# A change to a kernel

A Trainium2 kernel in raw Bass for eight cores. Each change is traced through the code before it is run; then its result is given, and at the end why.

## The inputs

From the reference program:

~~~python
D_MODEL = 1024
BATCH = 8
SEQ = 2048
DEPTH = 1
N_HEADS = 8
HEAD_DIM = 64
ATTN_WIDTH = N_HEADS * HEAD_DIM
IDX_HEADS = 8
IDX_DIM = 64
TOPK_MAX = 256
Q_BLOCK = 128
POOL_WINDOWS = (2, 4, 8, 16)
POOL_GROUPS = len(POOL_WINDOWS)
POOL_GROUP_DIM = 128
POOL_WIDTH = POOL_GROUPS * POOL_GROUP_DIM
D_FF = 2816
ROPE_THETA = 10000.0
EPS = 1e-6
SPLITS = (ATTN_WIDTH, HEAD_DIM, HEAD_DIM, IDX_HEADS * IDX_DIM, IDX_DIM, IDX_HEADS,
          POOL_WIDTH, D_MODEL, D_MODEL)
D_IN = sum(SPLITS)
SPLIT_POINTS = [int(c) for c in np.cumsum(SPLITS)[:-1]]
def setup_inputs(seed: int = 0) -> dict:
    key = jax.random.key(seed)
    ks = jax.random.split(key, 24)
    L = DEPTH
    f32 = jnp.float32
    def nrm(k, shape, fan_in):
        return jax.random.normal(k, shape, f32) * (fan_in ** -0.5)
    def gain(k, shape):
        return 1.0 + 0.02 * jax.random.normal(k, shape, f32)
    return {
        "x": jax.random.normal(ks[0], (BATCH, SEQ, D_MODEL), f32),
        "positions": jnp.broadcast_to(jnp.arange(SEQ, dtype=jnp.int32), (BATCH, SEQ)),
        "ffn1_norm": gain(ks[1], (L, D_MODEL)),
        "ffn1_w1": nrm(ks[2], (L, D_MODEL, D_FF), D_MODEL),
        "ffn1_w3": nrm(ks[3], (L, D_MODEL, D_FF), D_MODEL),
        "ffn1_w2": nrm(ks[4], (L, D_FF, D_MODEL), D_FF),
        "mix_norm": gain(ks[5], (L, D_MODEL)),
        "w_in": nrm(ks[6], (L, D_MODEL, D_IN), D_MODEL),
        "q_norm": gain(ks[7], (L, HEAD_DIM)),
        "k_norm": gain(ks[8], (L, HEAD_DIM)),
        "pool_w": nrm(ks[9], (L, POOL_GROUPS, POOL_GROUP_DIM, POOL_GROUP_DIM), POOL_GROUP_DIM),
        "pool_b": 0.02 * jax.random.normal(ks[10], (L, POOL_GROUPS, POOL_GROUP_DIM), f32),
        "pool_scale": gain(ks[11], (L, POOL_WIDTH)),
        "proj_attn": nrm(ks[12], (L, ATTN_WIDTH, D_MODEL), ATTN_WIDTH),
        "proj_pool": nrm(ks[13], (L, POOL_WIDTH, D_MODEL), POOL_WIDTH),
        "w_out": nrm(ks[14], (L, D_MODEL, D_MODEL), D_MODEL),
        "ffn2_norm": gain(ks[15], (L, D_MODEL)),
        "ffn2_w1": nrm(ks[16], (L, D_MODEL, D_FF), D_MODEL),
        "ffn2_w3": nrm(ks[17], (L, D_MODEL, D_FF), D_MODEL),
        "ffn2_w2": nrm(ks[18], (L, D_FF, D_MODEL), D_FF),
    }
~~~

## The kernel

This version passes the check below. Parts that the changes do not touch are left out, as marked.

~~~python
import collections
import contextlib
import numpy as np
import concourse.bass as bass
import concourse.mybir as mybir
from concourse.bass_utils import run_bass_kernel_spmd
F32 = mybir.dt.float32
BF16 = mybir.dt.bfloat16
I32 = mybir.dt.int32
ALU = mybir.AluOpType
AF = mybir.ActivationFunctionType
AX = mybir.AxisListType
D = 1024
S_LEN = 2048
NT = 16
NF = 22
EPS = 1e-6
NIT = 16
TOPK = 256
NEG = -1.0e30
PI = float(np.pi)
TWO_PI = 2.0 * PI
C_Q, C_K, C_V, C_QI, C_KI, C_WI, C_U, C_GA, C_GP = 0, 512, 576, 640, 1152, 1216, 1224, 1736, 2760
BLOCKS = [(0, 0), (0, 1), (0, 2), (1, 0), (0, 3), (1, 1), (1, 2), (1, 3)]
BLOCK_OF = {kc: fb for fb, kc in enumerate(BLOCKS)}
FW_SLOTS = 4
MW_SLOTS = 4
RING = (3, 4, 5)
Q_RING = 5
DOWN = [(0, 4), (4, 8), (8, 12), (12, 16), (16, 20), (20, 22)]
MIX_COLS = [1600] + [2048] * 6 + [1536] * 16 + [2048] * 4
MIX_AT = [sum(MIX_COLS[:i]) for i in range(len(MIX_COLS) + 1)]
LOADS = []
# ... lines 34 to 37 left out
LOAD_AT = {pc: j for j, pc in enumerate(LOADS)}
X_SLOT = {(0, 0): 0, (0, 1): 1, (0, 2): 0, (0, 3): 0, (1, 0): 1, (1, 1): 1, (1, 2): 1, (1, 3): 1}
COUNT_ON_ACT = [it % 3 != 2 for it in range(NIT)]
def score_units(t):
    span = (t + 1) * 128
    return [(j, s0, min(512, span - s0)) for j in range(4) for s0 in range(0, span, 512)]
def mask_units(t):
    return [(g0, min(t + 1, g0 + 8)) for g0 in range(0, t + 1, 8)]
def keys_before(t):
    return t * (t + 1) // 2
def make_plan():
    done = {}
    free = {"pe": 0.0, "act": 0.0, "dve": 0.0, "pool": 0.0}
    bank_free = {b: 0.0 for b in RING}
    order = []
    MM = 0.22
    def load_fw(i):
        return [], ("lw", i), [("pool", 0.6)], None
    def load_mix(j):
        return [], ("lm", j), [("pool", 0.6)], None
    def next_mix(piece, c):
        j = LOAD_AT[piece, c] + MW_SLOTS
        if j < len(LOADS):
            yield load_mix(j)
# ... lines 62 to 64 left out
        for fb in range(8):
# ... lines 66 to 96 left out
    def ffn_norm():
        for fb, (k, c) in enumerate(BLOCKS):
            for j in range(8):
                need = [("wo", c, j)] if k else [("xl", c)]
                yield need, ("fs", fb, j), [("act", 0.62)] + ([("pool", 1.3)] if j else []), None
            yield [("fs", fb, 7)], ("fr", fb), [("pe", 1.0), ("dve", 0.3), ("pool", 1.1)], ((1, RING), 1)
            yield [("fr", fb)], ("fb", fb), [("pe", 1.5), ("act", 0.62)], ((1, RING), 1)
            for j in range(8):
                need = [("fb", fb)] + ([("u3", 22 * fb - 1, 1)] if fb else [])
                yield need, ("ft", fb, j), [("dve", 0.73)], None
    def mix_in():
        for i in range(21):
            yield [("u3", 3 + i // 2, 1)], ("tab", i), [("dve", 0.8)], None
        yield [], ("tab", 21), [("act", 3.8)], None
        yield [], ("xl", 1), [], None
        for j in range(MW_SLOTS):
            yield load_mix(j)
        for c in range(4):
            for j in range(8):
                need = [("d", BLOCK_OF[0, c], j, 5)] + ([("p2", 4 * c - 1), ("i2", 4 * c - 1), ("q3", 4 * c - 1)] if c else [])
# ... lines 117 to 169 left out
    def scores():
        no = 0
        for t in range(NT):
            c = t // 4
            for (j, s0, n) in score_units(t):
                need = [("sc", no - 2)] if no >= 2 else []
                if j == 0 and s0 == 0:
                    need += [("i2", t), ("kt", c)] + ([("mk", t - 2)] if t >= 2 else [])
                us = n / 512
                if j == 0:
                    parts = [("pe", 0.1 + MM * us), ("act", 0.18 + 0.45 * us), ("dve", 0.36 + 1.1 * us)]
                else:
                    parts = [("pe", 0.1 + MM * us), ("act", 0.36 + 0.9 * us), ("dve", 0.36 + 1.1 * us)]
                yield need, ("sc", no), parts, ((2, RING), 1)
                no += 1
            done["last unit", t] = no - 1
    def search():
        for t in range(NT):
            span = (t + 1) * 128
            yield [("tile", t)], ("br", t, 0), [("dve", span * 0.00105 + 0.5 if t >= 2 else 0.2)], None
            if t >= 2:
                yield [], ("br", t, 1), [("dve", span * 0.00105 + 1.0)], None
            turned = [("mx", t - 1, len(mask_units(t - 1)) - 1)] if t else []
            if t >= 2:
                for it in range(NIT):
                    need = [("cn", t, it - 1)] if it else [("br", t, 1)] + turned
                    if COUNT_ON_ACT[it]:
                        yield need, ("cn", t, it), [("act", span * 0.00083 + 1.1)], None
                    else:
                        yield need, ("cn", t, it), [("dve", span * 0.00104 + 0.8)], None
            need = [("cn", t, NIT - 1) if t >= 2 else ("br", t, 0)] + turned
            yield need, ("mk", t), [("dve", span * 0.0006 + 0.5)], None
    def mask_turn():
        for t in range(NT):
            for i, (g0, g1) in enumerate(mask_units(t)):
                need = [("mk", t)] + ([("qk", keys_before(t) - 1)] if t else [])
                yield need, ("mx", t, i), [("pe", 0.07 * (g1 - g0)), ("act", 0.2 + 0.1 * (g1 - g0))], ((1, RING), 1)
    def attend_qk():
        e = 0
        for t in range(NT):
            last = len(mask_units(t)) - 1
            for jj in range(t + 1):
                need = [("mx", t, last), ("q3", t)] if jj == 0 else []
                if e >= 2:
                    need.append(("pv", e - 2))
                yield need, ("qk", e), [("pe", 0.08 + MM), ("act", 1.15), ("dve", 0.75)], ((2, RING), 1)
                e += 1
    def attend_pv():
        e = 0
        for t in range(NT):
            for jj in range(t + 1):
                need = [("qk", e)] + ([("fin", t - 1)] if t and jj == 0 else [])
                yield need, ("pv", e), [("pe", 2 * MM)], None
                e += 1
            yield [("pv", e - 1)], ("fin", t, 0), [("act", 1.2), ("dve", 3.4)], None
            yield ([("pa", 2 * t - 1)] if t and t % 4 == 0 else []), ("fin", t), [("dve", 1.5)], None
# ... lines 226 to 256 left out
    while any(th[1] for th in threads):
        now = free["pe"]
        best = None
        held = {}
        for rank, th in enumerate(threads):
            if th[1] is None:
                continue
            need, what, parts, banks = th[1]
            if any(k not in done for k in need):
                continue
            ready = max([done[k] for k in need], default=0.0)
            at, b = ready, ()
            if banks:
                b = tuple(sorted(sorted(banks[0][1], key=lambda z: max(bank_free[z], held.get(z, 0.0)))[:banks[0][0]]))
                at = max([at] + [max(bank_free[z], held.get(z, 0.0)) for z in b])
                if ready <= now + 0.5:
                    mine = sorted(banks[0][1], key=lambda z: bank_free[z])[:banks[0][0]]
                    for z in mine:
                        held[z] = max(held.get(z, 0.0), max(bank_free[y] for y in mine) + 1.0)
            late = max(at - now - 0.2, 0.0)
            if best is None or (late, rank) < best[0]:
                best = ((late, rank), th, at, b)
        th, at, b = best[1:]
        need, what, parts, banks = th[1]
        if what[0] == "qk":
            if table != "exp":
                free["act"] += 1.3
            table, since = "exp", now
        if parts and parts[-1][0] == "silu":
# ... lines 286 to 290 left out
        when = at
# ... lines 292 to 294 left out
            if banks and banks[1] == i:
                for z in b:
                    bank_free[z] = when
        done[what] = when
        if what[0] == "lw":
            done[what] = when + (8.0 if what[1] >= FW_SLOTS else 16.0)
        if what[0] == "lm":
            done[what] = when + 10.0
        if what[0] == "sc" and what[1] in tile_end:
            done["tile", tile_end.index(what[1])] = when
        if what[0] in ("xl", "xb"):
# ... lines 306 to 309 left out
PLAN, PLAN_END, PLAN_DONE, SILU = make_plan()
def build_nc():
    nc = bass.Bass("TRN2", target_bir_lowering=False)
    def din(name, shape, dt=F32):
        return nc.dram_tensor(name, list(shape), dt, kind="ExternalInput").ap()
# ... lines 315 to 321 left out
    out_d = nc.dram_tensor("out", [128, 4, 4096], F32, kind="ExternalOutput").ap()
    x1_d = nc.dram_tensor("x1", [128, 4, 4096], F32, kind="Internal").ap()
    with contextlib.ExitStack() as es:
        def keep(name, width, dt):
            return es.enter_context(nc.sbuf_tensor(name, [128, width], dt))[:]
        def sem(name):
            return es.enter_context(nc.semaphore(name))
# ... lines 329 to 334 left out
        nacc = keep("nacc", 512, F32)
        nsq = [keep("nsq%d" % i, 512, F32) for i in range(2)]
# ... lines 337 to 348 left out
        Rr = [keep("R%d" % i, 512, F32) for i in range(3)]
# ... lines 350 to 361 left out
        wsgn = keep("wsgn", 128, F32).rearrange("p (t h) -> p t h", t=NT)
        poolw = keep("poolw", 512, BF16).rearrange("p (g d) -> p g d", g=4)
        bsc = keep("bsc", 4, F32)
        w0 = keep("w0", NT, F32)
        halo = keep("halo", 64, F32).rearrange("p (g t) -> p g t", g=4)
        sm = keep("sm", 96, F32)
        pp = es.enter_context(nc.psum_tensor("pp", [128, 4096], F32))
        sc = [scb[:, 0:2048], scb[:, 2048:4096]]
        E = [Eb[:, 1024 * i:1024 * i + 1024] for i in range(2)]
# ... lines 371 to 374 left out
        zk = scr[:, 1024:1824].rearrange("p (t c) -> p t c", t=4)
# ... lines 376 to 392 left out
        def bank(b, n=512):
            return pp[:, b * 512:b * 512 + n]
        def bank_bf(b):
            return pp[:, b * 512:(b + 1) * 512].bitcast(BF16)
        def x_part(k, c, j, n=1):
            v = xs[:, X_SLOT[k, c]]
            return v[:, j, :] if n == 1 else v[:, j:j + n, :].rearrange("p j t -> p (j t)")
        def mix_w(j):
            return mslot[j % MW_SLOTS][:, 0:MIX_COLS[LOADS[j][0]]]
        def mix_half(j):
            return mslot[j % MW_SLOTS].rearrange("p (c f) -> p c f", c=4)
        d_cst, d_pos, d_pw, d_out, d_x1, d_xb = (sem(n) for n in ("d_cst", "d_pos", "d_poolw", "d_out", "d_x1_stored", "d_x1_back"))
        d_x = [sem("d_x%d" % t) for t in range(NT)]
        d_fw = [sem("d_fw%d" % i) for i in range(FW_SLOTS)]
        d_mw = [sem("d_mw%d" % i) for i in range(MW_SLOTS)]
        g_set, g_c, g_fa, g_frs, g_ma, g_mrs, g_rk, g_qa, g_pool, g_mg = (sem(n) for n in ("g_set", "g_chain", "g_ffn_sum", "g_ffn_rstd", "g_mix_sum", "g_mix_rstd", "g_rk", "g_q_roped", "g_windows", "g_merged"))
        a_tab, a_fsq, a_frb, a_th = sem("a_tables"), sem("a_ffn_square"), sem("a_ffn_rstd"), sem("a_tanh")
        a_msq, a_mrb, a_zk, a_kT = sem("a_mix_square"), sem("a_mix_rstd"), sem("a_zk"), sem("a_kT")
        a_zi, a_qiT, a_zq, a_qT, a_u, a_yp = sem("a_zi"), sem("a_qiT"), sem("a_zq"), sem("a_qT"), sem("a_u"), sem("a_ypT")
        a_s, a_cnt, a_mid, a_mT, a_e, a_sum = sem("a_relu"), sem("a_count"), sem("a_mid"), sem("a_maskT"), sem("a_exp"), sem("a_sums")
        a_ga, a_gp = sem("a_gate_attn"), sem("a_gate_pool")
        v_id, v_tab, v_c = sem("v_ident"), sem("v_tables"), sem("v_chain")
        v_fss, v_fh, v_u, v_g, v_res = sem("v_ffn_sumsq"), sem("v_ffn_hT"), sem("v_silu"), sem("v_gT"), sem("v_residual")
        v_mss, v_mt, v_ssk, v_kk, v_qir, v_ssq, v_qr, v_pl = (sem(n) for n in ("v_mix_sumsq", "v_mix_hT", "v_ssk", "v_kk", "v_qi_roped", "v_ssq", "v_qr", "v_pooled"))
        v_s, v_mid, v_mk, v_pt, v_ya = sem("v_score"), sem("v_mid"), sem("v_mask"), sem("v_probs"), sem("v_yaT")
        v_m1, v_m2, v_mo = sem("v_m1"), sem("v_m2"), sem("v_mix_out")
        p_fr, p_fb, p_h1, p_h3, p_w2, p_acc = sem("p_ffn_sums"), sem("p_ffn_rstd"), sem("p_h1"), sem("p_h3"), sem("p_w2_group"), sem("p_acc")
        p_mr, p_mb, p_kv, p_kt, p_zi, p_qiT, p_zq, p_qT, p_u, p_yp = (sem(n) for n in ("p_mix_sums", "p_mix_rstd", "p_kv", "p_kT", "p_zi", "p_qiT", "p_zq", "p_qT", "p_u", "p_yp"))
        p_s, p_mx, p_qk, p_pv = sem("p_score"), sem("p_maskT"), sem("p_qk"), sem("p_pv")
        p_ga, p_pa, p_gp, p_pp, p_wo = sem("p_gate_attn"), sem("p_proj_attn"), sem("p_gate_pool"), sem("p_proj_pool"), sem("p_mix_out")
        UNITS = [(t, j, s0, n) for t in range(NT) for (j, s0, n) in score_units(t)]
        UNIT_OF = {u[:3]: i for i, u in enumerate(UNITS)}
        LAST_UNIT = [max(i for i, u in enumerate(UNITS) if u[0] == t) for t in range(NT)]
        S_FUSED = [j == 0 for t, j, s0, n in UNITS]
        RELUS, RELU_OF = [], []
        for no in range(len(UNITS)):
            RELUS.append(2 * no - sum(S_FUSED[:no + 1]))
            RELU_OF += [(no, hp) for hp in range(2) if hp or not S_FUSED[no]]
        KEYS = [(t, jj) for t in range(NT) for jj in range(t + 1)]
        MASKS_TO = [sum(len(mask_units(s)) for s in range(t + 1)) for t in range(NT)]
        N_ACT = sum(COUNT_ON_ACT)
        N_DVE = NIT - N_ACT
        def acts(t, it):
            return N_ACT * (t - 2) + sum(COUNT_ON_ACT[:it])
        def dves(t, it):
            return (N_DVE + 1) * (t - 2) + 1 + it - sum(COUNT_ON_ACT[:it])
        def tensor(e):
            busy = {}
            def take(b):
                if b in busy:
                    e.wait_ge(busy[b][0], busy[b][1])
            e.wait_ge(g_set, 5)
            mx_no = 0
            for step in PLAN:
                kind = step[0]
                if kind == "fr":
                    fb, b = step[1:]
                    e.wait_ge(g_fa, 7 * fb + 7)
                    take(b)
                    for tl in range(4):
                        mm = e.matmul(bank(b)[:, tl:tl + 1], lhsT=nacc[:, tl * 128:(tl + 1) * 128], rhs=onesf, start=True, stop=True)
# ... lines 454 to 465 left out
                elif kind == "u1":
# ... lines 467 to 473 left out
                    if f == 0:
                        e.wait_ge(v_fh, 8 * fb + 4 * half + 4)
                    wv = fslot[(33 * fb + f) % FW_SLOTS][:, 0:1024].rearrange("p (c j) -> p c j", c=8)
                    for c in range(4 * half, 4 * half + 4):
# ... lines 478 to 588 left out
                elif kind == "p2":
# ... lines 590 to 593 left out
                    take(b)
                    e.matmul(bank(b), lhsT=poolw[:, u % 4, :], rhs=pooled[u % 2], start=True, stop=True).then_inc(p_yp, 1)
                    busy[b] = (a_yp, u + 1)
                elif kind == "sc":
# ... lines 598 to 603 left out
                    take(b1)
                    e.matmul(bank(b0, n), lhsT=qiTr[0:64, t % Q_RING, j, :], rhs=kiT2[0:64, s0:s0 + n], start=True, stop=True)
                    e.matmul(bank(b1, n), lhsT=qiTr[64:128, t % Q_RING, j, :], rhs=kiT2[64:128, s0:s0 + n], start=True, stop=True).then_inc(p_s, 1)
                    busy[b0] = (v_s, 2 * no + 1) if S_FUSED[no] else (a_s, RELUS[no] + 1)
                    busy[b1] = (a_s, RELUS[no] + 2)
                elif kind == "mx":
                    t, i, b = step[1:]
                    g0, g1 = mask_units(t)[i]
# ... lines 612 to 619 left out
                elif kind == "qk":
# ... lines 621 to 626 left out
                    e.matmul(bank(b0), lhsT=kT2[0:64, jj * 128:(jj + 1) * 128], rhs=qTr[0:64, t % Q_RING, :, :], start=True, stop=True)
                    e.matmul(bank(b1), lhsT=kT2[64:128, jj * 128:(jj + 1) * 128], rhs=qTr[64:128, t % Q_RING, :, :], start=True, stop=True).then_inc(p_qk, 1)
                    busy[b0] = busy[b1] = (a_e, no + 1)
                elif kind == "pv":
                    no = step[1]
                    t, jj = KEYS[no]
                    e.wait_ge(v_pt, no + 1)
                    if jj == 0:
                        take(6)
                    for hp in range(2):
                        mm = e.matmul(bank(6 + hp), lhsT=vaug[:, 2 * jj + 1 - hp:2 * jj + 3 - hp, :].rearrange("p b d -> p (b d)"), rhs=E[no % 2][:, hp * 512:hp * 512 + 512], start=jj == 0, stop=jj == t)
                    mm.then_inc(p_pv, 1)
                    busy[6] = (v_ya, t + 1)
                elif kind in ("ga", "gp"):
                    m, b = step[1:]
                    j = LOAD_AT[7 + 2 * (m % 8) + (kind == "gp"), m // 8]
# ... lines 643 to 652 left out
                elif kind in ("pa", "pp"):
# ... lines 654 to 656 left out
                    if m % 8 == 0:
                        e.wait_ge(v_ya, 4 * c4 + 4)
                        e.wait_ge(a_yp, 4 * c4 + 4)
                    wv = mix_w(j)[:, 1024:1536].rearrange("p (c f) -> p c f", c=4)
# ... lines 661 to 679 left out
        def scalar(e):
            mx_no = 0
            for step in PLAN:
# ... lines 683 to 687 left out
                elif kind == "fs":
# ... lines 689 to 692 left out
                    elif j % 2 == 0:
                        e.wait_ge(d_x[4 * c + j // 2], 16)
                    if j == 0:
                        if fb:
                            e.wait_ge(p_fr, fb)
                    elif j < 3:
                        if fb:
                            e.wait_ge(g_fa, 7 * fb)
                            e.wait_ge(v_fh, 8 * fb)
                    else:
                        e.wait_ge(g_fa, 7 * fb + j - 2)
                    e.activation(out=nsq[j % 2] if j else nacc, in_=x_part(k, c, j), func=AF.Square).then_inc(a_fsq, 1)
                elif kind == "fb":
                    fb, b = step[1:]
                    e.wait_ge(p_fb, fb + 1)
                    e.activation(out=nrb, in_=bank(b), func=AF.Copy).then_inc(a_frb, 1)
                elif kind == "u1" and step[2] == 1:
# ... lines 710 to 712 left out
                    if n >= 2:
                        e.wait_ge(v_g, n - 1)
                    if SILU[n]:
                        e.activation(out=th[n % 2], in_=bank(b), func=AF.Silu).then_inc(a_th, 1)
                    else:
                        e.activation(out=th[n % 2], in_=bank(b), func=AF.Tanh, scale=0.5).then_inc(a_th, 1)
                elif kind == "ms":
                    c, j = step[1:]
                    e.wait_ge(v_res, 8 * BLOCK_OF[0, c] + j + 1)
                    if j == 0:
                        if c:
# ... lines 724 to 735 left out
                elif kind == "kv":
                    t, b = step[1:]
                    e.wait_ge(p_kv, t + 1)
                    e.activation(out=zk[:, t % 4, :], in_=bank(b, 200), func=AF.Copy).then_inc(a_zk, 1)
                elif kind == "kt":
                    c, b = step[1:]
# ... lines 742 to 767 left out
                elif kind == "q3":
                    t, b = step[1:]
                    e.wait_ge(p_qT, t + 1)
                    if t >= Q_RING:
                        e.wait_ge(p_qk, keys_before(t - Q_RING + 1))
                    e.activation(out=qTr[:, t % Q_RING, :, :], in_=bank_bf(b)[:, 0:512].rearrange("p (j t) -> p j t", j=4), func=AF.Copy).then_inc(a_qT, 1)
                elif kind == "p0":
# ... lines 775 to 789 left out
                elif kind == "sc":
                    no, b0, b1 = step[1:]
                    t, j, s0, n = UNITS[no]
                    e.wait_ge(p_s, no + 1)
                    for hp, b in ((0, b0), (1, b1)):
                        if S_FUSED[no] and hp == 0:
                            continue
                        r = RELUS[no] + hp
                        if r >= 3:
                            old, ohp = RELU_OF[r - 3]
                            e.wait_ge(v_s, 2 * old + ohp + 1)
                        e.activation(out=Rr[r % 3][:, 0:n], in_=bank(b, n), func=AF.Relu, scale=wabs[:, t, 2 * j + hp:2 * j + hp + 1]).then_inc(a_s, 1)
                elif kind == "cn" and COUNT_ON_ACT[step[2]]:
                    t, it = step[1:]
# ... lines 804 to 807 left out
                    if it:
                        e.wait_ge(a_mid, acts(t, it))
                    e.activation(out=maskb[:, 0:span], in_=sc[t % 2][:, 0:span], func=AF.Sign, scale=-1.0, bias=mid, accum_out=cnta).then_inc(a_cnt, 1)
                    e.wait_ge(a_cnt, 2 * acts(t, it) + 1)
                    e.activation(out=side, in_=cnta, func=AF.Sign, scale=-1.0, bias=half_at[:, t - 2:t - 1]).then_inc(a_cnt, 1)
                    e.wait_ge(a_cnt, 2 * acts(t, it) + 2)
                    e.activation(out=mid, in_=side, func=AF.Identity, scale=steps[:, it + 1:it + 2], bias=mid).then_inc(a_mid, 1)
                elif kind == "mx":
                    t, i, b = step[1:]
                    g0, g1 = mask_units(t)[i]
                    if i == 0 and t:
                        e.wait_ge(v_pt, keys_before(t))
                    mx_no += 1
                    e.wait_ge(p_mx, mx_no)
                    e.activation(out=mT[:, g0 * 128:g1 * 128], in_=bank_bf(b)[:, 0:(g1 - g0) * 128], func=AF.Copy).then_inc(a_mT, 1)
                elif kind == "qk":
# ... lines 824 to 827 left out
                    e.activation(out=E[no % 2][:, 0:512], in_=bank(b0), func=AF.Exp, scale=0.125)
                    e.activation(out=E[no % 2][:, 512:1024], in_=bank(b1), func=AF.Exp, scale=0.125).then_inc(a_e, 1)
                elif kind == "fin" and step[2:] == (0,):
                    t = step[1]
                    e.wait_ge(p_pv, keys_before(t + 1))
                    if t:
                        e.wait_ge(v_ya, t)
                    e.activation(out=rcp[0:64, :], in_=pp[64:128, 3072:3584], func=AF.Copy).then_inc(a_sum, 1)
                    e.activation(out=rcp[64:128, :], in_=pp[0:64, 3584:4096], func=AF.Copy).then_inc(a_sum, 1)
# ... lines 837 to 851 left out
        def vector(e):
# ... lines 853 to 856 left out
            for step in PLAN:
# ... lines 858 to 897 left out
                    else:
                        op.then_inc(v_c, 1)
                        c += 1
                elif kind == "fr":
                    fb, b = step[1:]
                    k, ch = BLOCKS[fb]
                    cols = slice(32 * k + 4 * ch, 32 * k + 4 * ch + 4)
                    e.wait_ge(p_fr, fb + 1)
                    e.tensor_scalar(out=ssb[:, cols], in0=bank(b, 4), scalar1=1.0 / D, scalar2=EPS, op0=ALU.mult, op1=ALU.add).then_inc(v_fss, 1)
                elif kind == "ft":
                    fb, j = step[1:]
# ... lines 909 to 912 left out
                    elif j == 0:
                        e.wait_ge(p_h3, 22 * fb)
                    e.scalar_tensor_tensor(out=hT[:, j, :], in0=x_part(k, ch, j), scalar=gcol[:, 2 * k, j:j + 1], in1=nrb, op0=ALU.mult, op1=ALU.mult).then_inc(v_fh, 1)
                elif kind == "u1" and step[2] == 1 and not SILU[step[1]]:
                    n = step[1]
                    e.wait_ge(a_th, n + 1)
                    e.scalar_tensor_tensor(out=th[n % 2], in0=th[n % 2], scalar=1.0, in1=bank((52 * (n // 22) + 2 * (n % 22)) % 3), op0=ALU.add, op1=ALU.mult).then_inc(v_u, 1)
                elif kind == "u3" and step[2] == 1:
                    n = step[1]
# ... lines 922 to 925 left out
                    if SILU[n]:
                        e.wait_ge(a_th, n + 1)
                        e.scalar_tensor_tensor(out=gT[:, n % 22, :], in0=th[n % 2], scalar=2.0, in1=u3, op0=ALU.mult, op1=ALU.mult).then_inc(v_g, 1)
                    else:
                        e.wait_ge(v_u, n + 1 - sum(SILU[m] for m in range(n)))
                        e.tensor_tensor(out=gT[:, n % 22, :], in0=th[n % 2], in1=u3, op=ALU.mult).then_inc(v_g, 1)
                elif kind == "d" and step[3] == 5:
                    fb, dj = step[1:3]
# ... lines 934 to 950 left out
                elif kind == "kd1":
# ... lines 952 to 959 left out
                    e.wait_ge(v_c, c)
                    e.tensor_scalar(out=ssk, in0=ssk, scalar1=1.0 / 64, scalar2=EPS, op0=ALU.mult, op1=ALU.add).then_inc(v_ssk, 1)
                elif kind == "kd2":
                    ch = step[1]
# ... lines 964 to 972 left out
                    if step[2] == 0:
                        e.wait_ge(g_rk, ch + 1)
                        if ch == 0:
                            e.wait_ge(a_tab, 2)
                        e.tensor_tensor(out=kraw, in0=kraw, in1=rk.unsqueeze(2).to_broadcast([128, 4, 64]), op=ALU.mult).then_inc(v_c, 1)
                        c += 1
                        e.wait_ge(v_c, c)
                        e.tensor_tensor(out=kraw, in0=kraw, in1=gk.unsqueeze(1).to_broadcast([128, 4, 64]), op=ALU.mult).then_inc(v_c, 1)
                        c += 1
                    elif step[2] == 1:
# ... lines 983 to 988 left out
                    else:
# ... lines 990 to 992 left out
                            e.tensor_tensor(out=kd[:, :, :, 0, :], in0=aa[:, :, :, 0, :], in1=bb[:, :, :, 0, :], op=ALU.subtract)
                            e.tensor_tensor(out=kd[:, :, :, 1, :], in0=aa[:, :, :, 1, :], in1=bb[:, :, :, 1, :], op=ALU.add)
                        e.tensor_copy(out=vaug[:, 8 * ch + 1:8 * ch + 9:2, :], in_=zk[:, :, 128:192])
                        e.tensor_copy(out=w0[:, tsl].unsqueeze(2), in_=zk[:, :, 192:193])
                        e.scalar_tensor_tensor(out=wabs[:, tsl, :], in0=zk[:, :, 192:200], scalar=-1.0, in1=zk[:, :, 192:200], op0=ALU.mult, op1=ALU.max)
                        e.tensor_scalar(out=wsgn[:, tsl, :], in0=zk[:, :, 192:200], scalar1=0.0, scalar2=2.0, op0=ALU.is_ge, op1=ALU.mult).then_inc(v_c, 1)
                        c += 1
                        e.wait_ge(v_c, c)
                        e.tensor_scalar(out=wsgn[:, tsl, :], in0=wsgn[:, tsl, :], scalar1=-1.0, scalar2=None, op0=ALU.add).then_inc(v_kk, 1)
                elif kind == "i1":
                    t = step[1]
# ... lines 1004 to 1017 left out
                    else:
                        e.wait_ge(v_c, marks["roped"])
                        e.tensor_tensor(out=r8[:, :, 0, :], in0=a8[:, :, 0, :], in1=b8[:, :, 0, :], op=ALU.subtract)
                        e.tensor_tensor(out=r8[:, :, 1, :], in0=a8[:, :, 1, :], in1=b8[:, :, 1, :], op=ALU.add).then_inc(v_qir, 1)
                elif kind == "q1" and step[2] == 0:
                    t = step[1]
# ... lines 1024 to 1028 left out
                    e.wait_ge(v_c, c)
                    e.tensor_reduce(out=ssq, in_=qb.rearrange("p (h d) -> p h d", h=8), axis=AX.X, op=ALU.add).then_inc(v_c, 1)
                    c += 1
                    e.wait_ge(v_c, c)
                    e.tensor_scalar(out=ssq, in0=ssq, scalar1=1.0 / 64, scalar2=EPS, op0=ALU.mult, op1=ALU.add).then_inc(v_ssq, 1)
                elif kind == "q2":
                    t = step[1]
                    e.wait_ge(g_qa, t + 1)
                    e.tensor_tensor(out=qr.rearrange("p (h d) -> p h d", h=8), in0=qa.rearrange("p (h d) -> p h d", h=8),
                                    in1=rq.unsqueeze(2).to_broadcast([128, 8, 64]), op=ALU.mult).then_inc(v_qr, 1)
                elif kind == "p1":
                    u = step[1]
# ... lines 1041 to 1056 left out
                elif kind == "sc":
                    no, b0, b1 = step[1:]
                    t, j, s0, n = UNITS[no]
                    scv = sc[t % 2][:, s0:s0 + n]
                    for hp in range(2):
                        h = 2 * j + hp
                        R = Rr[(RELUS[no] + hp) % 3][:, 0:n]
                        if h == 0:
                            e.wait_ge(p_s, no + 1)
                            if t >= 2:
                                e.wait_ge(v_mk, t - 1)
                            e.tensor_scalar(out=scv, in0=bank(b0, n), scalar1=0.0, scalar2=w0[:, t:t + 1], op0=ALU.max, op1=ALU.mult).then_inc(v_s, 1)
                        else:
                            e.wait_ge(a_s, RELUS[no] + 1 + hp)
                            e.wait_ge(v_s, 2 * no + 1 if hp else 2 * UNIT_OF[t, j - 1, s0] + 2)
                            e.scalar_tensor_tensor(out=scv, in0=R, scalar=wsgn[:, t, h:h + 1], in1=scv, op0=ALU.mult, op1=ALU.add).then_inc(v_s, 1)
                elif kind == "br":
                    t, part = step[1:]
                    span = (t + 1) * 128
                    diag = sc[t % 2][:, span - 128:span]
                    if part == 0:
                        e.wait_ge(v_s, 2 * LAST_UNIT[t] + 2)
                        e.tensor_tensor(out=diag, in0=diag, in1=cmask, op=ALU.add).then_inc(v_c, 1)
                        c += 1
                        e.wait_ge(v_c, c)
                        if t >= 2:
                            e.tensor_reduce(out=lo, in_=sc[t % 2][:, 0:span - 128], axis=AX.X, op=ALU.min).then_inc(v_c, 1)
                            c += 1
                        else:
# ... lines 1086 to 1088 left out
                    else:
                        e.wait_ge(v_c, marks["lo"])
                        e.tensor_reduce(out=tmp, in_=sc[t % 2][:, 0:span], axis=AX.X, op=ALU.max).then_inc(v_c, 1)
                        c += 1
                        e.wait_ge(v_c, c)
# ... lines 1094 to 1098 left out
                        e.wait_ge(v_c, c)
                        e.tensor_tensor(out=mid, in0=lo, in1=steps[:, 0:1], op=ALU.add).then_inc(v_mid, 1)
                elif kind == "cn" and not COUNT_ON_ACT[step[2]]:
                    t, it = step[1:]
                    span = (t + 1) * 128
                    e.wait_ge(v_mid, dves(t, it))
                    e.wait_ge(a_mid, acts(t, it))
                    e.tensor_scalar(out=maskb[:, 0:span], in0=sc[t % 2][:, 0:span], scalar1=mid, scalar2=None, op0=ALU.is_ge, op1=ALU.add, accum_out=cnt).then_inc(v_c, 1)
                    c += 1
                    e.wait_ge(v_c, c)
# ... lines 1109 to 1155 left out
                elif kind == "pp":
# ... lines 1157 to 1159 left out
                    e.wait_ge(p_pp, m + 1)
                    e.scalar_tensor_tensor(out=s, in0=s, scalar=1.0, in1=bank(step[2]), op0=ALU.add, op1=ALU.mult).then_inc(v_m2, 1)
                elif kind == "wo":
                    ch, dj, b = step[1:]
# ... lines 1164 to 1166 left out
                    e.wait_ge(p_wo, 8 * ch + dj + 1)
                    e.scalar_tensor_tensor(out=xv, in0=bank(b), scalar=0.5, in1=xv, op0=ALU.mult, op1=ALU.add).then_inc(v_mo, 1)
        def gpsimd(e):
            c = 0
# ... lines 1171 to 1178 left out
            for step in PLAN:
                kind = step[0]
                if kind == "lw":
# ... lines 1182 to 1190 left out
                        else:
                            e.wait_ge(p_acc, 8 * fo + 8)
                    if i == 1:
                        e.wait_ge(d_x[2], 16)
                    if j < 22:
                        e.dma_start(out=fslot[i % FW_SLOTS], in_=up_d[k][:, 2048 * j:2048 * j + 2048]).then_inc(d_fw[i % FW_SLOTS], 16)
                    else:
# ... lines 1198 to 1216 left out
                            e.wait_ge(p_wo, 8 * co + 2 * (o - 23) + 2)
                    piece = LOADS[j][0]
                    e.dma_start(out=mix_w(j), in_=mix_d[:, MIX_AT[piece]:MIX_AT[piece + 1]]).then_inc(d_mw[j % MW_SLOTS], 16)
                elif kind == "fs" and step[2]:
                    fb, j = step[1:]
                    e.wait_ge(a_fsq, 8 * fb + j + 1)
                    if j >= 2:
                        e.wait_ge(g_fa, 7 * fb + j - 1)
                    e.tensor_tensor(out=nacc, in0=nacc, in1=nsq[j % 2], op=ALU.add).then_inc(g_fa, 1)
                elif kind == "fr":
                    fb = step[1]
                    k, ch = BLOCKS[fb]
                    cols = slice(32 * k + 4 * ch, 32 * k + 4 * ch + 4)
                    e.wait_ge(d_cst, 16)
                    e.wait_ge(v_fss, fb + 1)
                    e.tensor_tensor(out=rstd[:, cols], in0=ssb[:, cols], in1=mhalf[:, 0:4], op=ALU.pow).then_inc(g_frs, 1)
                elif kind == "ms" and step[2]:
                    ch, j = step[1:]
                    e.wait_ge(a_msq, 8 * ch + j + 1)
                    if j >= 2:
                        e.wait_ge(g_ma, 7 * ch + j - 1)
                    e.tensor_tensor(out=macc, in0=macc, in1=msq[j % 2], op=ALU.add).then_inc(g_ma, 1)
                elif kind == "mr":
                    ch = step[1]
# ... lines 1241 to 1294 left out
                elif kind == "pp":
# ... lines 1296 to 1303 left out
                    e.wait_ge(v_m1, m + 1)
                    e.tensor_tensor(out=mg[:, m % 8, :], in0=sg[0], in1=sg[1], op=ALU.add).then_inc(g_mg, 1)
        def sync(e):
            e.dma_start(out=cst, in_=cst_d).then_inc(d_cst, 16)
            e.dma_start(out=posi, in_=pos_d).then_inc(d_pos, 16)
            for i in range(4):
                e.dma_start(out=x_part(0, 0, 2 * i, 2), in_=x_d[:, 0, 1024 * i:1024 * i + 1024]).then_inc(d_x[i], 16)
            for step in PLAN:
                kind = step[0]
                if kind == "xl":
                    ch = step[1]
                    if ch == 1:
                        e.wait_ge(v_g, 8)
                    else:
                        e.wait_ge(d_x1, 64 if ch == 2 else 192)
                        e.wait_ge(v_mt, 8 if ch == 2 else 24)
                    for i in range(4):
                        e.dma_start(out=x_part(0, ch, 2 * i, 2), in_=x_d[:, ch, 1024 * i:1024 * i + 1024]).then_inc(d_x[4 * ch + i], 16)
                elif kind == "xb":
                    ch = step[1]
# ... lines 1324 to 1331 left out
                elif kind == "d" and step[3] == 5 and step[2] % 2:
                    fb, dj = step[1:3]
                    k, ch = BLOCKS[fb]
                    i = dj // 2
                    e.wait_ge(v_res, 8 * fb + dj + 1)
                    if k:
                        e.dma_start(out=out_d[:, ch, 1024 * i:1024 * i + 1024], in_=x_part(1, ch, 2 * i, 2)).then_inc(d_out, 16)
                    else:
                        e.dma_start(out=x1_d[:, ch, 1024 * i:1024 * i + 1024], in_=x_part(0, ch, 2 * i, 2)).then_inc(d_x1, 16)
            e.wait_ge(d_out, 16 * NT)
        block = es.enter_context(nc.Block())
        block.tensor(tensor)
# ... lines 1344 to 1348 left out
_NC_CACHE = {}
# ... lines 1350 to 1363 left out
def _rows(w):
    return np.asarray(w, np.float32).reshape(-1, 128, w.shape[-1]).transpose(1, 0, 2)
def _lay_up(w1, w3):
    both = np.stack([_rows(w1).reshape(128, 8, NF, 128), _rows(w3).reshape(128, 8, NF, 128)], axis=1)
    return np.ascontiguousarray(both.transpose(0, 3, 1, 2, 4).reshape(128, -1))
def _lay_down(w2):
    return np.ascontiguousarray(_rows(w2).reshape(128, NF, 8, 128).transpose(0, 2, 1, 3).reshape(128, -1))
def _to_chunks(x):
    return np.ascontiguousarray(x.reshape(4, 512, 8, 128).transpose(3, 0, 2, 1).reshape(128, 4, 4096))
def _from_chunks(y):
    return y.reshape(128, 4, 8, 512).transpose(1, 3, 2, 0).reshape(S_LEN, D)
# ... lines 1375 to 1378 left out
    parts = [kv]
# ... lines 1380 to 1413 left out
~~~

## The check

Each version is built for the chip and then run in the instruction-level simulator with its race detector on. The run must end, and the outputs must be finite and agree with the reference within bounds. A version can fail by a data race, a semaphore race, a deadlock, NaN or inf, wrong values, a read of memory that it has not written, or a refusal by the build. The simulator fills memory that was never written with NaN and refuses most reads of bytes that still belong to an earlier tile.

## Change 1, to the kernel above

~~~diff
--- before.py
+++ after.py
@@ -48,9 +48,11 @@
 def make_plan():
     done = {}
     free = {"pe": 0.0, "act": 0.0, "dve": 0.0, "pool": 0.0}
-    bank_free = {b: 0.0 for b in RING}
+    bank_free = {b: 0.0 for b in RING + (6, 7)}
+    attending = False
     order = []
     MM = 0.22
+    SLACK = 0.6
     def load_fw(i):
         return [], ("lw", i), [("pool", 0.6)], None
     def load_mix(j):
@@ -98,7 +100,7 @@
         for fb, (k, c) in enumerate(BLOCKS):
             for j in range(8):
                 need = [("wo", c, j)] if k else [("xl", c)]
-                yield need, ("fs", fb, j), [("act", 0.62)] + ([("pool", 1.3)] if j else []), None
+                yield need, ("fs", fb, j), [("act", 0.62)] + ([("pool", 1.35) if fb else ("dve", 0.72)] if j else []), None
             yield [("fs", fb, 7)], ("fr", fb), [("pe", 1.0), ("dve", 0.3), ("pool", 1.1)], ((1, RING), 1)
             yield [("fr", fb)], ("fb", fb), [("pe", 1.5), ("act", 0.62)], ((1, RING), 1)
             for j in range(8):
@@ -108,9 +110,9 @@
         for i in range(21):
             yield [("u3", 3 + i // 2, 1)], ("tab", i), [("dve", 0.8)], None
         yield [], ("tab", 21), [("act", 3.8)], None
-        yield [], ("xl", 1), [], None
+        yield [("u3", 15, 1)], ("xl", 1), [], None
         for j in range(MW_SLOTS):
-            yield load_mix(j)
+            yield [("d", 0, 2 * j, 0)], ("lm", j), [("pool", 0.6)], None
         for c in range(4):
             for j in range(8):
                 need = [("d", BLOCK_OF[0, c], j, 5)] + ([("p2", 4 * c - 1), ("i2", 4 * c - 1), ("q3", 4 * c - 1)] if c else [])
@@ -176,11 +178,7 @@
                 if j == 0 and s0 == 0:
                     need += [("i2", t), ("kt", c)] + ([("mk", t - 2)] if t >= 2 else [])
                 us = n / 512
-                if j == 0:
-                    parts = [("pe", 0.1 + MM * us), ("act", 0.18 + 0.45 * us), ("dve", 0.36 + 1.1 * us)]
-                else:
-                    parts = [("pe", 0.1 + MM * us), ("act", 0.36 + 0.9 * us), ("dve", 0.36 + 1.1 * us)]
-                yield need, ("sc", no), parts, ((2, RING), 1)
+                yield need, ("sc", no), [("pe", 0.1 + MM * us), ("act", 0.36 + 0.9 * us), ("dve", 0.36 + 1.1 * us)], ((2, RING), 1)
                 no += 1
             done["last unit", t] = no - 1
     def search():
@@ -218,7 +216,7 @@
         e = 0
         for t in range(NT):
             for jj in range(t + 1):
-                need = [("qk", e)] + ([("fin", t - 1)] if t and jj == 0 else [])
+                need = [("qk", e)] + ([("o banks",)] if jj == 0 else []) + ([("fin", t - 1)] if t and jj == 0 else [])
                 yield need, ("pv", e), [("pe", 2 * MM)], None
                 e += 1
             yield [("pv", e - 1)], ("fin", t, 0), [("act", 1.2), ("dve", 3.4)], None
@@ -262,15 +260,17 @@
             if th[1] is None:
                 continue
             need, what, parts, banks = th[1]
+            done["o banks",] = max(bank_free[6], bank_free[7])
             if any(k not in done for k in need):
                 continue
             ready = max([done[k] for k in need], default=0.0)
             at, b = ready, ()
             if banks:
-                b = tuple(sorted(sorted(banks[0][1], key=lambda z: max(bank_free[z], held.get(z, 0.0)))[:banks[0][0]]))
+                ring = banks[0][1] + (() if attending else (6, 7))
+                b = tuple(sorted(sorted(ring, key=lambda z: max(bank_free[z], held.get(z, 0.0)))[:banks[0][0]]))
                 at = max([at] + [max(bank_free[z], held.get(z, 0.0)) for z in b])
                 if ready <= now + 0.5:
-                    mine = sorted(banks[0][1], key=lambda z: bank_free[z])[:banks[0][0]]
+                    mine = sorted(ring, key=lambda z: bank_free[z])[:banks[0][0]]
                     for z in mine:
                         held[z] = max(held.get(z, 0.0), max(bank_free[y] for y in mine) + 1.0)
             late = max(at - now - 0.2, 0.0)
@@ -279,6 +279,7 @@
         th, at, b = best[1:]
         need, what, parts, banks = th[1]
         if what[0] == "qk":
+            attending = True
             if table != "exp":
                 free["act"] += 1.3
             table, since = "exp", now
@@ -295,7 +296,14 @@
             if banks and banks[1] == i:
                 for z in b:
                     bank_free[z] = when
+        if parts and parts[-1][0] != "pe" and what[0] not in ("cn", "br"):
+            when += SLACK
+            for z in b:
+                bank_free[z] += SLACK
         done[what] = when
+        if what[0] == "fin" and len(what) == 2:
+            attending = False
+            bank_free[6] = bank_free[7] = when
         if what[0] == "lw":
             done[what] = when + (8.0 if what[1] >= FW_SLOTS else 16.0)
         if what[0] == "lm":
@@ -362,7 +370,6 @@
         wsgn = keep("wsgn", 128, F32).rearrange("p (t h) -> p t h", t=NT)
         poolw = keep("poolw", 512, BF16).rearrange("p (g d) -> p g d", g=4)
         bsc = keep("bsc", 4, F32)
-        w0 = keep("w0", NT, F32)
         halo = keep("halo", 64, F32).rearrange("p (g t) -> p g t", g=4)
         sm = keep("sm", 96, F32)
         pp = es.enter_context(nc.psum_tensor("pp", [128, 4096], F32))
@@ -397,6 +404,8 @@
         def x_part(k, c, j, n=1):
             v = xs[:, X_SLOT[k, c]]
             return v[:, j, :] if n == 1 else v[:, j:j + n, :].rearrange("p j t -> p (j t)")
+        def summed(fb, n):
+            return (g_fa, 7 * fb - 7 + n) if fb else (v_fa, n)
         def mix_w(j):
             return mslot[j % MW_SLOTS][:, 0:MIX_COLS[LOADS[j][0]]]
         def mix_half(j):
@@ -412,7 +421,7 @@
         a_s, a_cnt, a_mid, a_mT, a_e, a_sum = sem("a_relu"), sem("a_count"), sem("a_mid"), sem("a_maskT"), sem("a_exp"), sem("a_sums")
         a_ga, a_gp = sem("a_gate_attn"), sem("a_gate_pool")
         v_id, v_tab, v_c = sem("v_ident"), sem("v_tables"), sem("v_chain")
-        v_fss, v_fh, v_u, v_g, v_res = sem("v_ffn_sumsq"), sem("v_ffn_hT"), sem("v_silu"), sem("v_gT"), sem("v_residual")
+        v_fa, v_fss, v_fh, v_u, v_g, v_res = sem("v_ffn_sum"), sem("v_ffn_sumsq"), sem("v_ffn_hT"), sem("v_silu"), sem("v_gT"), sem("v_residual")
         v_mss, v_mt, v_ssk, v_kk, v_qir, v_ssq, v_qr, v_pl = (sem(n) for n in ("v_mix_sumsq", "v_mix_hT", "v_ssk", "v_kk", "v_qi_roped", "v_ssq", "v_qr", "v_pooled"))
         v_s, v_mid, v_mk, v_pt, v_ya = sem("v_score"), sem("v_mid"), sem("v_mask"), sem("v_probs"), sem("v_yaT")
         v_m1, v_m2, v_mo = sem("v_m1"), sem("v_m2"), sem("v_mix_out")
@@ -423,11 +432,6 @@
         UNITS = [(t, j, s0, n) for t in range(NT) for (j, s0, n) in score_units(t)]
         UNIT_OF = {u[:3]: i for i, u in enumerate(UNITS)}
         LAST_UNIT = [max(i for i, u in enumerate(UNITS) if u[0] == t) for t in range(NT)]
-        S_FUSED = [j == 0 for t, j, s0, n in UNITS]
-        RELUS, RELU_OF = [], []
-        for no in range(len(UNITS)):
-            RELUS.append(2 * no - sum(S_FUSED[:no + 1]))
-            RELU_OF += [(no, hp) for hp in range(2) if hp or not S_FUSED[no]]
         KEYS = [(t, jj) for t in range(NT) for jj in range(t + 1)]
         MASKS_TO = [sum(len(mask_units(s)) for s in range(t + 1)) for t in range(NT)]
         N_ACT = sum(COUNT_ON_ACT)
@@ -447,7 +451,7 @@
                 kind = step[0]
                 if kind == "fr":
                     fb, b = step[1:]
-                    e.wait_ge(g_fa, 7 * fb + 7)
+                    e.wait_ge(*summed(fb, 7))
                     take(b)
                     for tl in range(4):
                         mm = e.matmul(bank(b)[:, tl:tl + 1], lhsT=nacc[:, tl * 128:(tl + 1) * 128], rhs=onesf, start=True, stop=True)
@@ -604,8 +608,8 @@
                     take(b1)
                     e.matmul(bank(b0, n), lhsT=qiTr[0:64, t % Q_RING, j, :], rhs=kiT2[0:64, s0:s0 + n], start=True, stop=True)
                     e.matmul(bank(b1, n), lhsT=qiTr[64:128, t % Q_RING, j, :], rhs=kiT2[64:128, s0:s0 + n], start=True, stop=True).then_inc(p_s, 1)
-                    busy[b0] = (v_s, 2 * no + 1) if S_FUSED[no] else (a_s, RELUS[no] + 1)
-                    busy[b1] = (a_s, RELUS[no] + 2)
+                    busy[b0] = (a_s, 2 * no + 1)
+                    busy[b1] = (a_s, 2 * no + 2)
                 elif kind == "mx":
                     t, i, b = step[1:]
                     g0, g1 = mask_units(t)[i]
@@ -633,10 +637,11 @@
                     e.wait_ge(v_pt, no + 1)
                     if jj == 0:
                         take(6)
+                        take(7)
                     for hp in range(2):
                         mm = e.matmul(bank(6 + hp), lhsT=vaug[:, 2 * jj + 1 - hp:2 * jj + 3 - hp, :].rearrange("p b d -> p (b d)"), rhs=E[no % 2][:, hp * 512:hp * 512 + 512], start=jj == 0, stop=jj == t)
                     mm.then_inc(p_pv, 1)
-                    busy[6] = (v_ya, t + 1)
+                    busy[6] = busy[7] = (v_ya, t + 1)
                 elif kind in ("ga", "gp"):
                     m, b = step[1:]
                     j = LOAD_AT[7 + 2 * (m % 8) + (kind == "gp"), m // 8]
@@ -697,10 +702,10 @@
                             e.wait_ge(p_fr, fb)
                     elif j < 3:
                         if fb:
-                            e.wait_ge(g_fa, 7 * fb)
+                            e.wait_ge(*summed(fb - 1, 7))
                             e.wait_ge(v_fh, 8 * fb)
                     else:
-                        e.wait_ge(g_fa, 7 * fb + j - 2)
+                        e.wait_ge(*summed(fb, j - 2))
                     e.activation(out=nsq[j % 2] if j else nacc, in_=x_part(k, c, j), func=AF.Square).then_inc(a_fsq, 1)
                 elif kind == "fb":
                     fb, b = step[1:]
@@ -792,12 +797,9 @@
                     t, j, s0, n = UNITS[no]
                     e.wait_ge(p_s, no + 1)
                     for hp, b in ((0, b0), (1, b1)):
-                        if S_FUSED[no] and hp == 0:
-                            continue
-                        r = RELUS[no] + hp
+                        r = 2 * no + hp
                         if r >= 3:
-                            old, ohp = RELU_OF[r - 3]
-                            e.wait_ge(v_s, 2 * old + ohp + 1)
+                            e.wait_ge(v_s, r - 2)
                         e.activation(out=Rr[r % 3][:, 0:n], in_=bank(b, n), func=AF.Relu, scale=wabs[:, t, 2 * j + hp:2 * j + hp + 1]).then_inc(a_s, 1)
                 elif kind == "cn" and COUNT_ON_ACT[step[2]]:
                     t, it = step[1:]
@@ -898,6 +900,12 @@
                     else:
                         op.then_inc(v_c, 1)
                         c += 1
+                elif kind == "fs" and step[1] == 0 and step[2]:
+                    j = step[2]
+                    e.wait_ge(a_fsq, j + 1)
+                    if j >= 2:
+                        e.wait_ge(v_fa, j - 1)
+                    e.tensor_tensor(out=nacc, in0=nacc, in1=nsq[j % 2], op=ALU.add).then_inc(v_fa, 1)
                 elif kind == "fr":
                     fb, b = step[1:]
                     k, ch = BLOCKS[fb]
@@ -993,7 +1001,6 @@
                             e.tensor_tensor(out=kd[:, :, :, 0, :], in0=aa[:, :, :, 0, :], in1=bb[:, :, :, 0, :], op=ALU.subtract)
                             e.tensor_tensor(out=kd[:, :, :, 1, :], in0=aa[:, :, :, 1, :], in1=bb[:, :, :, 1, :], op=ALU.add)
                         e.tensor_copy(out=vaug[:, 8 * ch + 1:8 * ch + 9:2, :], in_=zk[:, :, 128:192])
-                        e.tensor_copy(out=w0[:, tsl].unsqueeze(2), in_=zk[:, :, 192:193])
                         e.scalar_tensor_tensor(out=wabs[:, tsl, :], in0=zk[:, :, 192:200], scalar=-1.0, in1=zk[:, :, 192:200], op0=ALU.mult, op1=ALU.max)
                         e.tensor_scalar(out=wsgn[:, tsl, :], in0=zk[:, :, 192:200], scalar1=0.0, scalar2=2.0, op0=ALU.is_ge, op1=ALU.mult).then_inc(v_c, 1)
                         c += 1
@@ -1060,14 +1067,13 @@
                     scv = sc[t % 2][:, s0:s0 + n]
                     for hp in range(2):
                         h = 2 * j + hp
-                        R = Rr[(RELUS[no] + hp) % 3][:, 0:n]
+                        R = Rr[(2 * no + hp) % 3][:, 0:n]
+                        e.wait_ge(a_s, 2 * no + 1 + hp)
                         if h == 0:
-                            e.wait_ge(p_s, no + 1)
                             if t >= 2:
                                 e.wait_ge(v_mk, t - 1)
-                            e.tensor_scalar(out=scv, in0=bank(b0, n), scalar1=0.0, scalar2=w0[:, t:t + 1], op0=ALU.max, op1=ALU.mult).then_inc(v_s, 1)
+                            e.tensor_scalar(out=scv, in0=R, scalar1=wsgn[:, t, 0:1], scalar2=None, op0=ALU.mult).then_inc(v_s, 1)
                         else:
-                            e.wait_ge(a_s, RELUS[no] + 1 + hp)
                             e.wait_ge(v_s, 2 * no + 1 if hp else 2 * UNIT_OF[t, j - 1, s0] + 2)
                             e.scalar_tensor_tensor(out=scv, in0=R, scalar=wsgn[:, t, h:h + 1], in1=scv, op0=ALU.mult, op1=ALU.add).then_inc(v_s, 1)
                 elif kind == "br":
@@ -1191,7 +1197,7 @@
                         else:
                             e.wait_ge(p_acc, 8 * fo + 8)
                     if i == 1:
-                        e.wait_ge(d_x[2], 16)
+                        e.wait_ge(d_x[1], 16)
                     if j < 22:
                         e.dma_start(out=fslot[i % FW_SLOTS], in_=up_d[k][:, 2048 * j:2048 * j + 2048]).then_inc(d_fw[i % FW_SLOTS], 16)
                     else:
@@ -1217,11 +1223,11 @@
                             e.wait_ge(p_wo, 8 * co + 2 * (o - 23) + 2)
                     piece = LOADS[j][0]
                     e.dma_start(out=mix_w(j), in_=mix_d[:, MIX_AT[piece]:MIX_AT[piece + 1]]).then_inc(d_mw[j % MW_SLOTS], 16)
-                elif kind == "fs" and step[2]:
+                elif kind == "fs" and step[1] and step[2]:
                     fb, j = step[1:]
                     e.wait_ge(a_fsq, 8 * fb + j + 1)
                     if j >= 2:
-                        e.wait_ge(g_fa, 7 * fb + j - 1)
+                        e.wait_ge(*summed(fb, j - 1))
                     e.tensor_tensor(out=nacc, in0=nacc, in1=nsq[j % 2], op=ALU.add).then_inc(g_fa, 1)
                 elif kind == "fr":
                     fb = step[1]
@@ -1313,7 +1319,7 @@
                 if kind == "xl":
                     ch = step[1]
                     if ch == 1:
-                        e.wait_ge(v_g, 8)
+                        e.wait_ge(v_g, 14)
                     else:
                         e.wait_ge(d_x1, 64 if ch == 2 else 192)
                         e.wait_ge(v_mt, 8 if ch == 2 else 24)
~~~

### Trace

1. Hunks in order.
 - `make_plan` gains `bank_free` entries for 6 and 7, an `attending` flag and `SLACK`.
 - `fs` steps cost DVE time when `fb` is 0. `xl` 1 now needs `("u3", 15, 1)`, and the first four `lm` loads need `("d", 0, 2*j, 0)`.
 - `sc` costs are made uniform. The first `pv` of a tile needs `("o banks",)`.
 - The selector widens a bank request by (6, 7) while not attending. `qk` sets the flag; the two-element `fin` clears it and stamps `bank_free[6]` and `bank_free[7]`. SLACK is added to completion times.
 - `w0` goes. `summed` and semaphore `v_fa` arrive. `S_FUSED`, `RELUS` and `RELU_OF` go.
 - PE: `fr` waits on `summed`, `sc` sets new `busy` values, `pv` takes bank 7 and marks it.
 - ACT: `fs` waits and `sc` relus change. DVE: new `fs` branch, `w0` copy dropped, `h == 0` score rewritten. Pool: `fs` only for `fb` above 0, and `d_x[1]` replaces `d_x[2]`. Sync: `v_g` 14 instead of 8.

2. The `nacc` sum for block 0. ACT writes `nacc` (j=0) and `nsq[j % 2]`, each raising `a_fsq`. DVE at j=1 waits `a_fsq` 2, covering both inputs; at j=2 it waits `a_fsq` 3 and `v_fa` 1; at j=7 it waits `a_fsq` 8 and `v_fa` 6. Every read after write on DVE has its wait, as the Trainium skill's Vector page requires. ACT at j=3 overwrites `nsq[1]` after `summed(0, 1)` = (`v_fa`, 1), the sum that read it; at j=7 it waits `v_fa` 5, the j=5 sum. PE `fr` 0 waits `v_fa` 7.

3. The switch to Pool at block 1. ACT j=0 waits `p_fr` 1, so PE has read `nacc`; j=1 waits `summed(0, 7)` = `v_fa` 7. Pool at j=1 waits `a_fsq` 10; at j=2 it waits `summed(1, 1)` = (`g_fa`, 1). Block 2, j=1 on ACT waits `summed(1, 7)` = `g_fa` 7; block 7's `fr` waits `g_fa` 49, and Pool makes 7 x 7 = 49 increments. Could Pool's first write of `nacc` race DVE's last? `p_fr` 1 stands between, through ACT's `a_fsq` 9. Hidden lines might name `g_fa`; all printed uses were converted.

4. Relu numbering. `r = 2 * no + hp`. Unit 1, hp=1 gives r=3, slot 0, wait `v_s` 1; slot 0 was r=0, consumed by the DVE op that raises `v_s` to 1. For r=100 the wait is `v_s` 98, raised by the consumer of r=97, which shares slot 1. DVE uses `Rr[(2 * no + hp) % 3]` and waits `a_s` `2 * no + 1 + hp`; the numbers agree through the last unit. PE now frees b0 at `a_s` `2 * no + 1` and b1 at `2 * no + 2`: ACT is the only reader of either bank, so DVE's former read needs no cover.

5. The `h == 0` score. `scv` = R x `wsgn[:, t, 0:1]`, where R = relu(|w| s), so w times relu(s) is preserved. `wsgn` is finished by the op with `.then_inc(v_kk, 1)`. Is it written before this read? `h == 1` read the same row of `wsgn` behind the same kind of `a_s` wait; `h == 0` now waits `a_s`, which follows the score matmul, which depends on `kiT2` and hence on `("kt", c)`. The wait lines for that transpose are left out, but `wabs`, written just before, is already consumed by ACT for this tile. Overwrite of `sc[t % 2]` keeps `v_mk` `t - 1`. `tensor_scalar` with `scalar2=None` is a form the file already uses. `w0` has no remaining printed reader.

6. Loads. `d_x[1]` is raised by sync's opening loop, without any wait. `v_g` 14 against plan key u3 15: at most 15 earlier increments are needed and 16 are planned before `xl`, so sync is released. `("d", 0, 2 * j, 0)` reaches dj 6 of 8 and group 0 of six. Moving `lm` later in Pool's queue still places it before its users in the plan, because `mix_in` yields it before the `ms` steps and its users come after those.

7. Banks 6 and 7 in the ring. `pp[64:128, 3072:3584]` is bank 6 and `3584:4096` is bank 7. A ring step planned there does `take(b)` and overwrites `busy[b]`; `pv` at jj=0 now takes both 6 and 7, which the old single take would have missed. After it, `busy[6] = busy[7] = (v_ya, t + 1)`, so the next borrower waits for the end of that tile's read. The first `qk` of a tile may itself draw 6 or 7, since `b` is chosen before `attending = True`; `pv` then waits (`a_e`, no + 1) after its own `v_pt` wait, which already covers it.

8. Can a borrower be planned in mid-accumulation? It would wait `v_ya` `t + 1`, which needs later `pv` steps on the same PE queue, so the kernel would hang. It requires the flag to be False after `pv` (t, 0). `fin` t-1 clears it and must precede that `pv`; a `qk` of tile t must be chosen between. Order for an ordinary tile: let T be `done` of the last `qk` of t-1. Both `pv` last and `mx` (t, 0) become ready at T. `pv` takes 0.44, after which `fin` (0) and `fin` are ready together. `mx` needs PE, ACT 0.2 + 0.1 per key block and SLACK 0.6, so `qk` (t, 0) follows about T + 1 to 2. `fin` is thus normally chosen first and the flag goes back up at `qk` (t, 0). `pv` (t, 0) must wait for `fin` done, about 6 later (1.2 + 3.4 + 1.5 plus SLACK).

9. First tile: `qk` 0 sets the flag, `pv` 0 is ready at `done` of `qk` 0 or at o banks. `qk` 1 needs `mx` (1), hence the same T; `qk` 2 needs `pv` 0. `fin` 0 again comes between unless the ranks starve it.

10. Special tiles: `fin` t for t = 4, 8, 12 needs `("pa", 2 * t - 1)`. If `pa` 7 lagged behind `mk` (5), `qk` (5, 0) and (5, 1) could be planned before `fin` 4, and then `pv` (5, 0) would run with the flag down until `qk` (5, 2). Tile 5's search alone is about 16 counts of roughly 1.6, near 30, and tile 4's similar; the merge has close to 48 between `fin` 3 and `mk` (5), against some 40 for its 16 loads at 10 with four slots. It closes by estimate only. The thread ranks and the merge generator are left out, so the margin cannot be settled.

11. Build side: SBUF shrinks by `w0`, one semaphore is added, and names removed (`RELUS`, `S_FUSED`, `w0`) are unused in printed lines. `done["o banks",]` makes the key `("o banks",)` that the need lists.

12. Weighing. Every counted chain closes. The riskiest new access is a ring write to bank 6 or 7 next to the `pv` accumulation: `take(6)`, `take(7)` and `busy[6] = busy[7] = (v_ya, t + 1)` protect the data, so the remaining danger is a hang if the planner lowers `attending` at the wrong moment. The printed timings put `fin` before the next tile's `qk`. The forecast is a pass, with a deadlock as the leading alternative.

Verdict before the run: it passes the check (chance of passing: 70 in 100).

### Result

The version deadlocked.

~~~text
DeadlockException: Deadlock detected!
simulate(): machine quiescent with 5 timeline(s) still parked — deadlock:
  Core 0: PE waits for DVE, DVE waits for ACT, ACT waits for PE.
  Core 0: PE is stuck at I-3040 (EventSemaphore, just before kernel.py:631): v_yaT (Sem183) is 5 and must be >= 6. DVE I-14366 (TensorTensor, kernel.py:1153) would add 1, but comes 31 instructions after I-14335, where DVE is stuck; 10 more instructions would add to it.
  Core 0: DVE is stuck at I-14335 (EventSemaphore, just before kernel.py:1139): a_exp (Sem158) is 17 and must be >= 18. ACT I-10374 (Activation, kernel.py:831) would add 1, but comes 3 instructions after I-10371, where ACT is stuck; 118 more instructions would add to it.
  Core 0: ACT is stuck at I-10371 (EventSemaphore, just before kernel.py:830): p_qk (Sem205) is 17 and must be >= 18. PE I-3043 (Matmult, kernel.py:632) would add 1, but comes 3 instructions after I-3040, where PE is stuck; 118 more instructions would add to it.
  Core 0: PL is stuck at I-17403 (EventSemaphore, just before kernel.py:1231): a_ffn_square (Sem141) is 31 and must be >= 32. ACT I-10381 (Activation, kernel.py:709) would add 1, but comes 10 instructions after I-10371, where ACT is stuck; 32 more instructions would add to it.
  Core 0: SP is stuck at I-18338 (EventSemaphore, just before kernel.py:1327): v_mix_hT (Sem172) is 16 and must be >= 24. DVE I-14491 (TensorScalarPtr, kernel.py:958) would add 1, but comes 156 instructions after I-14335, where DVE is stuck; 15 more instructions would add to it.
~~~

## Trying a fix

Step 10 found this: `v_yaT` 5 means `fin` 4 is over, `p_qk` 17 means `qk` (5, 0) and (5, 1) ran, and PE waits for `v_yaT` 6 before `qk` 17, tile 5's third. A repair must keep `attending` up at `fin` when the next tile's `qk` is already planned.

~~~diff
--- before.py
+++ after.py
@@ -303,5 +303,5 @@
         done[what] = when
         if what[0] == "fin" and len(what) == 2:
-            attending = False
+            attending = ("qk", keys_before(what[1] + 1)) in done
             bank_free[6] = bank_free[7] = when
         if what[0] == "lw":
~~~

`keys_before(t + 1)` is the first key of tile t + 1, so the flag now stands from that `qk` to its own `fin`, and every `pv` lies inside. No ring step can then wait for `v_ya` of an open tile. After tile 15 the key is 136, never planned, so the flag falls. The plan after `fin` 4 shifts, and a second fault in later blocks may surface; the invariant rests on no timing, so passing is likely. Chance of passing: 85 in 100.

The patched version passed the check.

The run confirms the cause and the cure: the simulator reached the end with no race reported; the patched version was not run on a chip. It keeps the lending of banks 6 and 7 and gives it up only where a tile's `fin` is planned after the next tile's first `qk`, until that next tile's `fin`. The try's "must" is too strong: naming the previous `fin` in the need of a tile's first `qk` would also keep that `fin` from clearing the next tile's flag (not run). Why `fin` 4 came late rests on left-out lines.

## Why change 1 failed

The rule comes from the code: banks 6 and 7 may not be lent in the plan from a tile's first `pv` to its `fin`. The flag is meant to cover that stretch by standing from the tile's first `qk`. The need lists of a tile's `qk` steps do not name the previous `fin`. Before the change every ring step drew from `RING`, so no `take` for a ring bank could wait for `v_ya`. A chip would hang too: the Trainium skill's hang page lists unsatisfiable waits, and PE's matmuls stay in program order.

The trace in hindsight. Step 10 went wrong after reaching the exact path: it closes it with "It closes by estimate only."

The estimate of 48 is not derived. Tile 5's search, near 30 by the trace's own figure, does not reach it, so it counts on part of tile 4's search falling between `fin` 3 and `mk` (5). But of tile 3's attention steps `turned` makes tile 4's counts wait only for its `mx`, which precedes its `qk` steps, so those counts may run before `fin` 3. Tile 5's counts alone come to about 27 (11 × 1.74 + 5 × 1.6), below the trace's own 40 for loads (not run).

The need lists sufficed without timing: they allow the next tile's `qk` before `fin`, while `attending = False` names no tile. Step 8 rested on the same usual order, and step 9 on "unless the ranks starve it". Step 12 then stated it as settled: "Every counted chain closes" and "The printed timings put `fin` before the next tile's `qk`" are both false for tile 5.

Step 6 is loose in its count, though its conclusion holds: `v_g` 14 needs 14 increments; 16 are planned by `("u3", 15, 1)`.

To carry over. When a planner guards a shared resource with one flag that overlapping items set and clear, check from the need lists whether the next item can set it before the previous one clears it. A cost estimate of the usual order does not close that.
